# A change to a kernel

A Trainium2 kernel in raw Bass. Each change is traced through the code before it is run; then its result is given, and at the end why.

## The inputs

From the reference program:

~~~python
D_MODEL = 1024
BATCH = 1
SEQ = 1024
DEPTH = 1
GLA_HEADS = 4
GLA_KEY_DIM = D_MODEL // 2
GLA_VALUE_DIM = D_MODEL
GLA_HEAD_K = GLA_KEY_DIM // GLA_HEADS
GLA_HEAD_V = GLA_VALUE_DIM // GLA_HEADS
GATE_RANK = 16
GATE_NORMALIZER = 16.0
CHUNK = 64
POOL_GROUPS = 4
POOL_WIDTH = D_MODEL // 2
POOL_GROUP_W = POOL_WIDTH // POOL_GROUPS
POOL_OUT_GROUP_W = D_MODEL // POOL_GROUPS
POOL_WINDOWS = (2, 4, 8, 16)
N_BRANCHES = 2
D_FF = -(-8 * D_MODEL // (3 * 256)) * 256
IN_WIDTH = 2 * GLA_KEY_DIM + 2 * GLA_VALUE_DIM + 2 * GATE_RANK + POOL_WIDTH + N_BRANCHES * D_MODEL
EPS = 1e-6
ML_HEADS = 4
ML_QK = 64
ML_V = 128
ML_CONV = 4
ML_CHUNK = 64
MLA_HEADS = 8
MLA_NOPE = 64
MLA_ROPE = 32
MLA_V = 64
MLA_Q_RANK = 256
MLA_KV_RANK = 128
ROPE_THETA = 10000.0
Q_BLOCK = 128
D_FF_2 = 4 * D_MODEL
ML_WIDTH = ML_HEADS * ML_V
MLA_WIDTH = MLA_HEADS * MLA_V
MIX_WIDTH = ML_WIDTH + MLA_WIDTH
QK_COLS = 2 * ML_HEADS * ML_QK
GATE_COLS = 2 * ML_HEADS
_drawn_inputs = setup_inputs
def setup_inputs(seed=0):
    out = dict(first_inputs(seed))
    for name, value in second_inputs(seed + 1).items():
        if name != "x":
            out[name + "_2"] = value
    return out
def setup_inputs(seed=0):
    import zlib
    import numpy as np
    out = dict(_drawn_inputs(seed))
    spreads = {}
    factors = {'b_decay_fwd': 3.6,
     'b_decay_bwd': 3.493,
     'conv_b_2': 23.009,
     'q_norm_2': 6.955,
     'kv_norm_2': 4.3,
     'ml_head_norm_2': 8.0}
    for name, (base, spread) in spreads.items():
        noise = np.random.default_rng([zlib.crc32(name.encode()), seed]).standard_normal(out[name].shape)
        drawn = base * np.exp(spread * noise) if base else spread * noise
        out[name] = jnp.asarray(drawn.astype(out[name].dtype))
    for name, factor in factors.items():
        out[name] = (out[name] * factor).astype(out[name].dtype)
    return out
~~~

## The kernel

This version passes the check below. Parts that the changes do not touch are left out, as marked.

~~~python
import itertools
from contextlib import ExitStack
import concourse.bass as bass
from concourse import mybir
ALU = mybir.AluOpType
ACT = mybir.ActivationFunctionType
AX = mybir.AxisListType
F32 = mybir.dt.float32
F32R = mybir.dt.float32r
I32 = mybir.dt.int32
BF16 = mybir.dt.bfloat16
P = 128
# ... lines 13 to 42 left out
NORMS = [("mix", 8), ("ffn", 8), ("final", 8), ("mix2", 0), ("post_mix", 8),
# ... lines 44 to 90 left out
    order = (0, 3, 4, 1, 2, 5, 6)
# ... lines 92 to 115 left out
class Step:
    def __init__(self, c, s=0, i=0):
        self.c, self.s, self.i = c, s, i
    def __add__(self, k):
        return Step(self.c + k, self.s, self.i)
    def times(self, m, plus=0):
        v = self.c * m + plus
        return self.i * (self.s * m) + v if self.s else v
    @property
    def par(self):
        return self.c % 2
    def nth(self, plus=0):
        v = self.c // 2 + 1 + plus
        return self.i * (self.s // 2) + v if self.s else v
    def landed(self):
        return self.i * (8 * self.s) + LANDED[self.c] if self.s else LANDED[self.c]
# ... lines 132 to 144 left out
PAIRED = ("x_loaded o_back gab_loaded  r_stored stored unit_out w_landed x_back x1_spilled").split()
# ... lines 146 to 164 left out
def two_block_kernel(nc, A, out):
# ... lines 166 to 180 left out
    proj = dram("proj", (N_IN * P, T))
# ... lines 182 to 191 left out
    with ctx:
        def sb(name, shape, dt=F32, c=ctx):
            return c.enter_context(nc.sbuf_tensor(name, shape, dt))
        S = {n: ctx.enter_context(nc.semaphore(n)) for n in SEMS}
# ... lines 196 to 321 left out
        def load_unit(sp, u, src, nk=KT, parts=None):
# ... lines 323 to 374 left out
        def mm_unit(pe, u, xhi, xlo, nk=KT, wait_k=None, pair=None, to=None, ks=None, w=None, begin=True, end=True,
                    halves=(0, 1), back=-1):
            pe.wait_ge(S["w_split"], u.times(1, 1))
            if pair is not None:
# ... lines 379 to 381 left out
            out = PS[u.par if pair is None else pair] if to is None else to
# ... lines 383 to 401 left out
        def norm_add(dve, name, k, src=None):
            m = SQ_BASE[name] + k
            sq = stage[:, m % 2, :] if src is None else src
# ... lines 405 to 445 left out
        def spread_at(pe, name, k0=3):
            return lambda k: norm_spread(pe, name) if k == k0 else None
# ... lines 448 to 453 left out
        OPERAND = {"mix": 0, "mix2": 8}
        def norm_act(act, name, ready, g=None, hi=None, src=acc, nk=KT, dst=rstd):
            for k in range(nk):
                ready(act, k)
                if hi is not None:
# ... lines 459 to 461 left out
        def norm_dve(dve, name, ready, g=None, hi=None, lo=None, src=acc, nk=KT):
            for k in range(nk):
                if hi is not None:
# ... lines 465 to 467 left out
        def lo_wait(pe, name):
            return lambda k: pe.wait_ge(S["lo_ready"], OPERAND[name] + k + 1)
        def no_wait(eng, k):
            pass
        def stores_before(u, first, before):
            f = first if first % 2 == u.par else first + 1
            return u.nth(-(f // 2 + 1) + before[u.par])
        def store_dve(dve, u, first, before, pair=None):
            dve.wait_ge(S["unit_done"], u.times(1, 1))
            if not (u.s == 0 and stores_before(u, first, before) == 0):
                v = stores_before(u, first, before)
                dve.wait_ge(S["stored"][u.par], v * 16)
            dve.tensor_tensor(stage[:, u.par, :], PS[u.par if pair is None else pair][:, :], rstd[:, :],
                              ALU.mult).then_inc(S["unit_out"][u.par], 1)
        def store_act(act, u, dst):
            act.wait_ge(S["unit_out"][u.par], u.nth())
            act.dma_start(dst, stage[:, u.par, :]).then_inc(S["stored"][u.par], 16)
        ALL_IN = (16 * ((N_IN + 1) // 2), 16 * (N_IN // 2))
        B2 = ((N_IN + 1) // 2, N_IN // 2)
        N0_IN2 = sum((U_IN2 + j) % 2 == 0 for j in range(N_IN2))
        ALL_IN2 = (ALL_IN[0] + 16 * N0_IN2, ALL_IN[1] + 16 * (N_IN2 - N0_IN2))
        def all_stored(eng, counts):
            for i in range(2):
                eng.wait_ge(S["stored"][i], counts[i])
        N_CONST = 7
        def start_pool(pool):
            pool.memset(ident[:, :], 0.0).then_inc(S["consts_ready"], 1)
            pool.memset(ones[:, :], 1.0).then_inc(S["consts_ready"], 1)
            pool.memset(maskb[:, :], 1.0).then_inc(S["consts_ready"], 1)
            pool.memset(negm[:, :], 0.0).then_inc(S["consts_ready"], 1)
            pool.wait_ge(S["consts_ready"], 4)
            pool.affine_select(out=ident[:, :], in_=ident[:, :], compare_op=ALU.not_equal, fill=1.0, base=0,
                               pattern=[[-1, P]], channel_multiplier=1).then_inc(S["consts_ready"], 1)
            pool.affine_select(out=maskb[:, :], in_=maskb[:, :], compare_op=ALU.is_gt, fill=0.0, base=0,
                               pattern=[[-1, P]], channel_multiplier=1).then_inc(S["consts_ready"], 1)
            pool.affine_select(out=negm[:, :], in_=negm[:, :], compare_op=ALU.is_ge, fill=-BIG, base=0,
                               pattern=[[-1, P]], channel_multiplier=1).then_inc(S["consts_ready"], 1)
        def start_sp(sp):
            def load_x(h):
                sp.dma_start(xin[:, 4 * h:4 * h + 4, :],
                             x_in[4 * h * P:(4 * h + 4) * P, :].rearrange("(c p) d -> p c d", p=P))\
                  .then_inc(S["x_loaded"][h], 16)
            load_x(0)
            for name, n in VEC_ROWS:
                v = A[name][0] if len(A[name].shape) > 1 else A[name]
                if len(v.shape) == 2:
                    v = v.rearrange("a n -> (a n)")
                sp.dma_start(vrow[VEC[name]:VEC[name] + n, :], v.rearrange("(k p) -> k p", p=P))\
                  .then_inc(S["vec_loaded"], 16)
            load_x(1)
        def start_pe(pe):
            pe.wait_ge(S["consts_ready"], N_CONST)
            for h in range(2):
                if h == 1:
                    pe.wait_ge(S["vec_loaded"], 16 * len(VEC_ROWS))
                    pe.transpose(PS[2][:, 0:NVEC], vrow[0:NVEC, :], ident[0:NVEC, 0:NVEC]).then_inc(S["vec_t"], 1)
                pe.wait_ge(S["x_loaded"][h], 16)
                for k in range(KT):
                    n = h * KT + k
                    if n >= 4:
                        pe.wait_ge(S["xt_ev"], n - 3)
                    bank = PS[n % 4 // 2][:, n % 2 * HALF:n % 2 * HALF + HALF]
                    for c in range(4):
                        tr = pe.transpose(bank[:, c * P:(c + 1) * P],
                                          xin[:, 4 * h + c, k * P:(k + 1) * P], ident[:, :])
                    tr.then_inc(S["xt_tr"], 1)
        def start_act(act):
            for h in range(2):
                if h == 1:
                    act.wait_ge(S["vec_t"], 1)
                    act.activation(cols[:, :], PS[2][:, 0:NVEC], ACT.Copy).then_inc(S["cols_ready"], 1)
                for k in range(KT):
                    n = h * KT + k
                    act.wait_ge(S["xt_tr"], n + 1)
                    act.activation(acc[:, k, h * HALF:(h + 1) * HALF],
                                   PS[n % 4 // 2][:, n % 2 * HALF:n % 2 * HALF + HALF], ACT.Copy)\
                       .then_inc(S["xt_ev"], 1)
            act.wait_ge(S["xt_ev"], 2 * KT)
            act.dma_start(tile_of(x_d, 0, KT), acc[:, :, :]).then_inc(S["x_spilled"], 16)
            act.wait_ge(S["cols_ready"], 1)
# ... lines 548 to 559 stand in the diff
            in_steps(sp, do)
        def in_pool(pool):
            in_steps(pool, lambda e, u, c0, j, r0=None: split_unit(e, u))
        def in_pe(pe):
# ... lines 564 to 570 stand in the diff
        def in_act(act):
            def do(e, u, c0, j, r0=None):
                store_act(e, u, proj[bass.ds(r0, P), :] if j is None else proj[j * P:(j + 1) * P, :])
            in_steps(act, do)
        def in_dve(dve):
            dve.wait_ge(S["rstd_ready"], NORM_AT["mix"] + 1)
            in_steps(dve, lambda e, u, c0, j, r0=None: store_dve(e, u, 0, (0, 0)))
        NORM16 = 1.0 / 16.0
        QSCALE = float(P) ** -0.5
        MID, END = (63, 64), (P - 1, 0)
        Ering = [lt[:, :], mn[:, :]]
        MID0 = 25
        MIDS = (N_IN - MID0) // GH
        def order(d):
            return list(range(C)) if d == 0 else list(range(C - 1, -1, -1))
        def mid_bank(i):
            return 1 if i == 1 else 0
        def mid_weights(sp, u):
            c0 = REST0 + (u - MID0) * P
            if u < N_IN:
                load_unit(sp, Step(u), w_in[:, :, c0:c0 + P])
# ... lines 592 to 602 stand in the diff
                    sp.wait_ge(S["qk_weighted"], 8 * h)
                sp.dma_start(gq, proj[h * P:(h + 1) * P, :]).then_inc(S["qk_loaded"], 16)
                sp.dma_start(gk, proj[(4 + h) * P:(5 + h) * P, :]).then_inc(S["qk_loaded"], 16)
                if h:
                    sp.wait_ge(S["vt_ready"], 2 * h)
                sp.dma_start(gv, tile_of(proj, 8 + 2 * h, 2)).then_inc(S["v_loaded"], 16)
            def gate(h):
# ... lines 610 to 617 stand in the diff
                    if h == GH - 1 and i == MIDS - 1:
                        sp.wait_ge(S["o_lo"], 1)
                        sp.dma_start(ub, proj[25 * P:26 * P, :]).then_inc(S["u_loaded"], 16)
                    sp.wait_ge(S["unit_out"][u.par], u.nth())
                    sp.dma_start(proj[u.c * P:(u.c + 1) * P, :], stage[:, u.par, :])\
                      .then_inc(S["stored"][u.par], 16)
                    mid_weights(sp, u.c + 2)
                    if i == 2 and h < GH - 1:
                        qkv(h + 1)
                    if i == 2 and h == GH - 1:
                        sp.wait_ge(S["qk_weighted"], 8 * GH)
                        sp.wait_ge(S["vt_ready"], 2 * GH)
                        sp.wait_ge(S["o_stored"], 32 * (GH - 1))
                        for k in range(6):
                            sp.dma_start(oback[k], o_d[k * P:(k + 1) * P, :]).then_inc(S["o_back"][k // 5], 16)
                if h < GH - 1:
                    gate(h + 1)
        def mid_pool(pool):
            for u in range(MID0, N_IN):
                split_unit(pool, Step(u))
        def wup_pool(pool):
            pool.memset(wup[:, :, :], 0.0).then_inc(S["wup_zero"], 1)
        def wup_sp(sp):
            sp.wait_ge(S["wup_zero"], 1)
            sp.dma_start(wup[0:16, 0, :], A["w_decay_up_fwd"][0]).then_inc(S["gla_loaded"], 16)
            sp.dma_start(wup[16:32, 1, :], A["w_decay_up_bwd"][0]).then_inc(S["gla_loaded"], 16)
        def gla_pe(pe):
            pe.wait_ge(S["gla_loaded"], 48)
            pe.wait_ge(S["unit_out"][1], MID0 // 2)
            def z(h, d):
                if d == 0 and h:
                    pe.wait_ge(S["state_step"], 14 * h)
                if d == 1:
                    pe.wait_ge(S["sc_fwd"], h + 1)
                for b in range(2):
                    mm = pe.matmul(PS[3 - 2 * d][:, b * HALF:(b + 1) * HALF], wup[:, d, h * P:(h + 1) * P],
                                   lrT[:, b * HALF:(b + 1) * HALF], start=True, stop=True)
                mm.then_inc(S["z_ready"], 1)
            def turn_v(h):
                pe.wait_ge(S["v_loaded"], 16 * (h + 1))
                if h:
                    pe.wait_ge(S["o_gate"], 4 * h - 1)
                for half in range(2):
                    if half:
                        pe.wait_ge(S["z_min"], 2 * h + 1)
                        pe.wait_ge(S["z_log"], 6 * h + 1)
                        if h:
                            pe.wait_ge(S["o_rstd"], h)
                    for c in range(4):
                        for e in range(2):
                            tr = pe.transpose(PS[2 + half][:, c * 256 + e * P:c * 256 + (e + 1) * P],
                                              gv[:, e, (4 * half + c) * P:(4 * half + c + 1) * P], ident[:, :])
                    tr.then_inc(S["vt_ready"], 1)
            def scores(h, d):
                n = 2 * h + d
                pe.wait_ge(S["qk_weighted"], 4 * n + 3)
                if d == 0 and h:
                    pe.wait_ge(S["o_gate"], 4 * h - 3)
                if d == 1:
                    u = Step(MID0 + MIDS * h + 1)
                    pe.wait_ge(S["unit_out"][u.par], u.nth())
                for c in range(C):
                    mm = pe.matmul(PS[1][:, c * P:(c + 1) * P], ks[:, c * P:(c + 1) * P],
                                   qs[:, c * P:(c + 1) * P], start=True, stop=True)
                mm.then_inc(S["sc_ready"], 1)
            def turn_k(h, d):
                n = 2 * h + d
                pe.wait_ge(S["qk_weighted"], 4 * n + 4)
                pe.wait_ge(S["vtok_ready"], 2 * h + 2)
                if n:
                    pe.wait_ge(S["state_step"], 7 * n)
                for c in range(C):
                    tr = pe.transpose(PS[2][:, c * P:(c + 1) * P], kd[:, c * P:(c + 1) * P], ident[:, :])
                tr.then_inc(S["kdt_ready"], 1)
            def keys_values(h, d):
                pe.wait_ge(S["kdtok_ready"], 2 * h + d + 1)
                for i, c in enumerate(order(d)[:C - 1]):
                    mm = pe.matmul(PS[3 - i // 4][:, i % 4 * 256:(i % 4 + 1) * 256], kdtok[:, c, :],
                                   vtok[:, c, :], start=True, stop=True)
                    if i == 3:
# ... lines 698 to 723 left out
            def mid_unit(h, i, amid=None):
                u = Step(MID0 + MIDS * h + i)
# ... lines 726 to 831 left out
        def gla_dve(dve):
# ... lines 833 to 839 left out
            def evacuate(h, i):
                store_dve(dve, Step(MID0 + MIDS * h + i), 0, (0, 0), pair=mid_bank(i))
# ... lines 842 to 1129 left out
        def x1_spilled(eng, k):
            eng.wait_ge(S["x1_spilled"][k % 2], 16 * (k // 2 + 1))
# ... lines 1132 to 1378 left out
        def mix1_dve(dve, i, steps):
            dve.wait_ge(S["h_times"], 3 * (i + 1))
            dve.wait_ge(*count("s_post", posted(2 * i + 1, "11")))
            mix(dve, i, 4 * i, steps)
# ... lines 1383 to 1461 left out
        def fin_ready(eng, n):
            eng.wait_ge(*count("s_post", posted(P1_LAST - 3 + n // 2, "21" if n == 6 else "12")))
# ... lines 1464 to 1554 left out
        def in2_sp(sp):
            for j, t in enumerate(IN2_ORDER):
# ... lines 1557 to 1571 left out
                if j == 8:
                    for i in range(3, 5):
                        sp.wait_ge(S["stored"][(U_IN2 + i) % 2], stored2(i))
                    sp.dma_start(lat[:, :, :], tile_of(proj2, 13, 3)).then_inc(S["lat_loaded"], 16)
                    sp.dma_start(KR, proj2[16 * P + 64:17 * P, :]).then_inc(S["lat_loaded"], 16)
                if j == 12:
                    for i in range(7, 9):
                        sp.wait_ge(S["stored"][(U_IN2 + i) % 2], stored2(i))
# ... lines 1580 to 1736 left out
        def gates_sp(sp):
            sp.wait_ge(S["x_spilled"], 32)
            sp.wait_ge(S["stored"][U_IN2 % 2], stored2(0))
# ... lines 1740 to 2390 left out
        def wo2_act(act):
            def tile(n):
# ... lines 2393 to 2397 left out
                if t is None:
# ... lines 2399 to 2592 left out
        def pair_weights(sp, p):
# ... lines 2594 to 2600 left out
            for i, c0 in enumerate(cols_):
                sp.dma_start(raw_of(p)[:, i, :, :], w[:, k0:k0 + 2 * n, c0:c0 + P])\
# ... lines 2603 to 2660 left out
        def weight_lo(eng, m):
# ... lines 2662 to 2665 left out
            eng.wait_ge(*count("sw_hi", parted(m)))
            if m and low_on_dve(m) != low_on_dve(m - 1):
                eng.wait_ge(*count("sw_lo", parted(m - 1)))
            eng.tensor_tensor(wslo[ring(m)][:, 0:n], weight_block(p, r), wshi[ring(m)][:, 0:n].bitcast(F32),
# ... lines 2670 to 2852 left out
        def mix(dve, h, n0, steps):
# ... lines 2854 to 2966 left out
        def mix2_dve(dve, q, steps):
            dve.wait_ge(*count2("h_square", 4 * q + 4))
            mix(dve, q, BEFORE2["h_mixed"] + 4 * q, steps)
# ... lines 2970 to 3276 left out
        def _(act):
            start_act(act)
            norm_act(act, "mix", no_wait, "norm_mix", h1hi)
# ... lines 3280 to 3306 left out
        def _(dve):
            norm_dve(dve, "mix", no_wait, "norm_mix", h1hi, h1lo)
# ... lines 3309 to 3350 left out
~~~

## The check

Each version is built for the chip and then run in the instruction-level simulator with its race detector on. The run must end, and the outputs must be finite and agree with the reference within bounds. A version can fail by a data race, a semaphore race, a deadlock, NaN or inf, wrong values, a read of memory that it has not written, or a refusal by the build. The simulator fills memory that was never written with NaN and refuses most reads of bytes that still belong to an earlier tile.

## Change 1, to the kernel above

~~~diff
--- before.py
+++ after.py
@@ -548,12 +548,12 @@
         LR0 = 3072
         REST0 = LR0 + 32
         def in_steps(eng, do):
-            for j in range(2):
-                do(eng, Step(j), j * P, j)
+            do(eng, Step(0), 0, 0)
+            do(eng, Step(1), LR0, 24)
             with eng.Fori(0, 11) as i:
                 for j in range(2):
-                    do(eng, Step(2 + j, 2, i), i * (2 * P) + (2 + j) * P, None, i * (2 * P) + (2 + j) * P)
-            do(eng, Step(24), LR0, 24)
+                    do(eng, Step(2 + j, 2, i), i * (2 * P) + (1 + j) * P, None, i * (2 * P) + (1 + j) * P)
+            do(eng, Step(24), 23 * P, 23)
         def in_sp(sp):
             def do(e, u, c0, j, r0=None):
                 load_unit(e, u, w_in[:, :, bass.ds(c0, P)] if j is None else w_in[:, :, c0:c0 + P])
@@ -564,7 +564,7 @@
             def do(e, u, c0, j, r0=None):
                 first = j == 0
                 mm_unit(e, u, h1hi, h1lo, wait_k=lo_wait(e, "mix") if first else
-                        spread_at(e, "mix") if j == 1 else None)
+                        spread_at(e, "mix") if c0 is LR0 else None)
                 if first:
                     norm_sum(e, "mix", KT)
             in_steps(pe, do)
@@ -592,11 +592,8 @@
             else:
                 ya_wo_unit(sp, u - N_IN)
         def gla_sp(sp):
-            for u in (MID0, MID0 + 1):
-                mid_weights(sp, u)
             sp.wait_ge(S["x_spilled"], 16)
-            for i in range(2):
-                sp.wait_ge(S["stored"][i], 16 * ((MID0 + 1 - i) // 2))
+            sp.wait_ge(S["stored"][1], 16)
             sp.dma_start(lrT, proj[24 * P:24 * P + 32, :]).then_inc(S["gla_loaded"], 16)
             def qkv(h):
                 if h:
@@ -610,8 +607,12 @@
                 if h:
                     sp.wait_ge(S["o_gate"], 4 * h)
                 sp.dma_start(gr, tile_of(proj, 16 + 2 * h, 2)).then_inc(S["r_loaded"], 16)
+            for i in range(2):
+                sp.wait_ge(S["stored"][i], 16 * 9)
             qkv(0)
             gate(0)
+            for u in (MID0, MID0 + 1):
+                mid_weights(sp, u)
             for h in range(GH):
                 for i in range(MIDS):
                     u = Step(MID0 + MIDS * h + i)
~~~

### Trace

1. The hunks, in order.
 - `in_steps`: unit 1 now takes columns `LR0` and proj tile 24. Loop units 2..23 take tiles 1..22, and unit 24 takes tile 23.
 - `in_pe`: the `spread_at` hook is selected by `c0 is LR0` instead of `j == 1`.
 - `gla_sp`, first part: the two `mid_weights` calls leave the head. The wait on both `stored` counts becomes `S["stored"][1] >= 16` before the `lrT` load.
 - `gla_sp`, second part: waits of `16 * 9` on both `stored` semaphores come before `qkv(0)` and `gate(0)`. The `mid_weights` calls for units 25 and 26 follow them.

2. Tile map. The loop passes row `i*(2*P) + (1+j)*P` with Step `2+j+2i`.
 - i=0: unit 2 gives tile 1 and unit 3 gives tile 2.
 - i=5: unit 12 gives tile 11 and unit 13 gives tile 12.
 - i=10: unit 22 gives tile 21 and unit 23 gives tile 22.
 - Unit 24 gives tile 23, unit 0 gives tile 0 and unit 1 gives tile 24.
 All tiles 0..24 are written once, and for 1 <= t <= 23 tile t comes from unit t+1. Column starts match rows. LR0 = 3072 = 24*128, so tile 24 carries the same 128 columns as before.

3. Does the hook still fire once, on unit 1? `do(eng, Step(1), LR0, 24)` passes the very object named `LR0`, and the closure compares that name by identity, so it is true. The other values are 0, `23 * P` and a loop expression, and none is that object. `first` still selects only j == 0. The norm sum follows unit 0 and the spread sits in unit 1, as before.

4. `lrT` load. Tile 24 is stored by unit 1, the first store on `stored[1]`. Could another store supply part of the 16? For unit 3, `stores_before` is `nth(-1)` = 2 - 1 = 1, so DVE runs `dve.wait_ge(S["stored"][u.par], v * 16)` with 16 before writing `stage[:, 1, :]`. ACT issues unit 3's store only after `unit_out`. Unit 1's store is therefore complete before unit 3's begins, and 16 identifies it. The destination's old readers: `x_spilled >= 16` stays in front, and unit 1's store follows its evacuation, which follows the DVE norm and `rstd_ready`. The allocation of `lrT` is left out, so other overlaps cannot be examined.

5. What does 16*9 cover? Per parity, stores are serialized by the same DVE wait.
 - `stored[0] >= 144`: units 0, 2, ..., 16 (nine), that is tiles 0, 1, 3, 5, 7, 9, 11, 13, 15.
 - `stored[1] >= 144`: units 1, 3, ..., 17 (nine), that is tiles 24, 2, 4, ..., 16.
 Together these are tiles 0..16 and 24.

6. `qkv(0)` reads tile 0, tile 4, and `tile_of(proj, 8 + 2 * h, 2)` = tiles 8 and 9. Those are units 0, 5, 9 and 10, all covered.

7. `gate(0)` runs `sp.dma_start(gr, tile_of(proj, 16 + 2 * h, 2))` with h=0: tiles 16 and 17. Tile 16 is unit 17, covered. Tile 17 is unit 18, of even parity and the tenth store on `stored[0]`, which needs 160. The wait asks for 144. `if h:` skips the only wait inside `gate`. In the old order tile 17 was unit 17, and the waits were 16*13 and 16*12, so every tile was covered.

8. Could another chain close unit 18's store before that read? Its completion is observed by DVE at unit 20, where `stores_before` = 10 gives 160. SP would have to wait on something following that evacuation. SP's previous work is the weight loads through unit 24, and `load_unit` is left out. The unit-20 evacuation frees the PSUM bank for unit 22. A load of unit 24 that waited only for unit 22's split, itself waiting for the matmul of unit 20, would reach only the evacuation of unit 18. That evacuation precedes the store's DMA. The old `mid_weights` for 25 and 26, which could have pulled SP further along, now come after `gate(0)`. `wup_sp` waits for `wup_zero`; were `wup_pool` placed after `in_pool`, it might carry a longer chain. Its call site is left out, and neither function was written to guard proj.

9. Do queues order it? The store is issued on ACT and the load on SP. The Trainium skill's DMA page says a DMA reading what an earlier one wrote needs the earlier one's completion semaphore, since neither the same queue nor the same engine orders them. ACT's store of unit 18 to proj tile 17 and SP's load of that tile are thus unordered on the printed lines. The `qkv(0)` DMAs in between add no wait.

10. Later gates. GH is 4. IN_WIDTH is 5664, so the rest is (5664 - 3104)/128 = 20 units, N_IN is 45 and MIDS is 5. `gate(1)` reads tiles 18 and 19 (units 19 and 20), after SP has waited `unit_out` for units 25..29. The unit 25 evacuation waited `stored[1] >= 192` (through unit 23), and unit 26's waited `stored[0] >= 208` (through unit 24). So `gate(1..3)`, up to tile 23 from unit 24, are ordered. `qkv(1..3)` needs tiles 1..3, 5..7 and 10..15, all at most 16 and already covered by the 144 waits. Only tile 17 is uncovered.

11. Could moving the mid loads block? The PE work of units 25 and 26 waits for their weights. SP reaches these loads after stores of units up to 17, which depend on loads already issued. `gla_pe` waits `unit_out[1] >= 12`, met by unit 23. No cycle appears, and the order of the `w_landed` increments is unchanged: 24, 25, 26.

12. Weighing. The remap, the hook, the `lrT` wait and the later gates hold. The `gate(0)` load of tile 17 is one store short on the even semaphore (144 where 160 is required). Only an unseen chain through `load_unit` or the placement of `wup_sp` could order it. The forecast is a DRAM data race between unit 18's store to proj and SP's load of `gr`.

Verdict before the run: it fails with a data race (chance of passing: 22 in 100).

### Result

The version failed with a data race.

~~~text
RaceCondition: Single-core race (core 0)
READ(proj) without proper synchronization with prior op WRITE(proj) that updates stored0 to 160, but this READ only waited on stored0 >= 144. Both are SDMA packets (numbered per (queue, engine) ring, over the whole run, in the order their producers registered them): prior is packets on HWDGE queue of Activation (qActDynamicHW) engines 0,1,2,3,4,5,6,7,8,9,10,11,12,13,14,15 (#19 on engine 0); current is packets on HWDGE queue of SP (qSPDynamicHW) engines 0,1,2,3,4,5,6,7,8,9,10,11,12,13,14,15 (#49 on engine 0): different DMA queues, and nothing but a waited semaphore orders packets across queues. [cut]
Prior Instruction I-2875 : ACT DMACopy out=[dt.float32@proj_set:R[Activation_tmp_2873][[1024, 128], [1, 1024]], R64[Activation_bcreg1_lo:Activation_bcreg1_hi]] in=[dt.float32@stage_set:[[2048, 128], [1, 1024]], R64[Activation_bcreg1_lo:Activation_bcreg1_hi]] queue=qActDynamicHW mode=Copy oob_is_err=True cce_op=AluOpType.bypass single_packet=False ant_dge_precooked=True  update:S[stored0]+=16
Current Instruction I-238 :  SP DMACopy out=[dt.float32@acc_set+4096:[[8192, 128], [1024, 2], [1, 1024]]] in=[dt.float32@proj_set+2097152:[[1024, 128], [131072, 2], [1, 1024]]] queue=qSPDynamicHW mode=Copy oob_is_err=True cce_op=AluOpType.bypass single_packet=False ant_dge_precooked=True  update:S[r_loaded]+=16
~~~

## Trying a fix

Step 7 found this fault. The prior write is unit 18's store, which takes `stored0` to 160; the read, I-238, starts at proj element 2097152, which is tile 16, and spans tile 17. It waited only for 144. The even count must be 160; the odd 144 suffices.

~~~diff
--- before.py
+++ after.py
@@ -609,5 +609,5 @@
                 sp.dma_start(gr, tile_of(proj, 16 + 2 * h, 2)).then_inc(S["r_loaded"], 16)
             for i in range(2):
-                sp.wait_ge(S["stored"][i], 16 * 9)
+                sp.wait_ge(S["stored"][i], 16 * (10 - i))
             qkv(0)
             gate(0)
~~~

The waits become 160 on `stored[0]` and 144 on `stored[1]`, covering tiles 0 to 17 and 24. Unit 18 needs only weights loaded earlier, so no deadlock should arise. The remaining risk is that the early loads of `gq`, `gk`, `gv` or `gr` overwrite storage that units 19 to 24 still use; those allocations are left out. The first message may have hidden such a race, but it named only the one missing store. Chance of passing: 80 in 100.

The patched version passed the check.

The pass confirms that 160 and 144 order both early loads, and that the later gates need no further wait; the patched version was not run on a chip. The patch cures the fault. It also holds `qkv(0)` for unit 18's store, which that call does not read; a wait of 160 inside `gate(0)`, before the `gr` load, would avoid this. The pass showed no race from the early loads, a risk the forecast left to unprinted allocations.

## Why change 1 failed

The deciding rule stands in the message: nothing but a waited semaphore orders packets across queues; and the Trainium skill's DMA page tells the author of a DMA that reads what an earlier one wrote to wait on the earlier one's completion semaphore, since no queue supplies that order. Before the change tile 17 came from unit 17, and SP waited 208 and 192, every unit through 24, ahead of both early loads. A chip may load a stale tile 17 into `gr`. No chip run shows how often.

The trace in hindsight. The forecast of the trace was right, and step 7 decided it. The failing run settles the doubt of step 8: nothing in `load_unit` or the placement of `wup_sp` orders the read, since the detector found no path. Steps 8 and 11 rested partly on left-out lines, among them the waits in `load_unit` and the `w_landed` counts. Step 10 found the later gates ordered through the evacuations of units 25 and 26. The waits of the patch do not cover units 19 to 24, whose tiles those gates read, and the patched version passed, so that chain held in the check, as did step 11's finding of no deadlock.

To carry over. When a change permutes which unit stores which tile, or lowers the store counts waited for, map every tile of each early load back to its unit, parity and ordinal, the last tile of a multi-tile load included, and compare 16 times that ordinal with the wait. Where the wait falls short, the load is still safe if another chain of waits, begun by a wait for that store's full count, reaches it, as for the later gates here.
